# A change to a kernel

A Trainium2 kernel in raw Bass. Each change is traced through the code before it is run; then its result is given, and at the end why.

## The inputs

From the reference program:

~~~python
D_MODEL = 1024
BATCH = 1
SEQ = 256
DEPTH = 1
HEAD_DIM = 64
N_HEADS_MOBA = 8
N_HEADS_FOX = 8
MOBA_WIDTH = N_HEADS_MOBA * HEAD_DIM
FOX_WIDTH = N_HEADS_FOX * HEAD_DIM
MIX_WIDTH = MOBA_WIDTH + FOX_WIDTH
IN_WIDTH = 3 * MOBA_WIDTH + 3 * FOX_WIDTH + N_HEADS_FOX
MOBA_BLOCK = 256
MOBA_TOPK = 3
MOBA_QCHUNK = 64
FOX_QBLOCK = 128
N_BUCKETS = 32
MAX_DISTANCE = 128
N_MEM = 256
XATTN_HEADS = 4
XATTN_HEAD_DIM = D_MODEL // XATTN_HEADS
PEER_HEADS = 8
PEER_NKEYS = 128
PEER_N_EXPERTS = PEER_NKEYS * PEER_NKEYS
PEER_TOPK = 16
PEER_DKEY = 128
PEER_TOKEN_CHUNK = 128
EPS = 1e-6
NEG_INF = -1e30
kernel_name = "hymba_moba_fox_peer_layer"
_drawn_inputs = setup_inputs
def setup_inputs(seed: int = 0) -> dict:
    key = jax.random.key(seed)
    ks = jax.random.split(key, 24)
    nrm = lambda k, shape, s: jax.random.normal(k, shape, jnp.float32) * s
    gain = lambda k, shape: 1.0 + 0.01 * jax.random.normal(k, shape, jnp.float32)
    L = DEPTH
    return {
        "x": nrm(ks[0], (BATCH, SEQ, D_MODEL), 1.0),
        "mem": nrm(ks[1], (BATCH, N_MEM, D_MODEL), 1.0),
        "norm_mix": gain(ks[2], (L, D_MODEL)),
        "w_in": nrm(ks[3], (L, D_MODEL, IN_WIDTH), D_MODEL ** -0.5),
        "b_forget": 2.0 + 0.1 * jax.random.normal(ks[4], (L, N_HEADS_FOX), jnp.float32),
        "rel_bias": nrm(ks[5], (N_BUCKETS, N_HEADS_MOBA), 0.5),
        "g_moba_out": gain(ks[6], (L, MOBA_WIDTH)),
        "g_fox_out": gain(ks[7], (L, FOX_WIDTH)),
        "w_out": nrm(ks[8], (L, MIX_WIDTH, D_MODEL), MIX_WIDTH ** -0.5),
        "norm_xattn": gain(ks[9], (L, D_MODEL)),
        "norm_mem": gain(ks[10], (L, D_MODEL)),
        "w_xq": nrm(ks[11], (L, D_MODEL, D_MODEL), D_MODEL ** -0.5),
        "w_xk": nrm(ks[12], (L, D_MODEL, D_MODEL), D_MODEL ** -0.5),
        "w_xv": nrm(ks[13], (L, D_MODEL, D_MODEL), D_MODEL ** -0.5),
        "w_xo": nrm(ks[14], (L, D_MODEL, D_MODEL), D_MODEL ** -0.5),
        "norm_ffn": gain(ks[15], (L, D_MODEL)),
        "w_peer_query": nrm(ks[16], (L, D_MODEL, PEER_HEADS * PEER_DKEY), D_MODEL ** -0.5),
        "peer_subkeys_1": nrm(ks[17], (L, PEER_HEADS, PEER_NKEYS, PEER_DKEY // 2), (PEER_DKEY // 2) ** -0.5),
        "peer_subkeys_2": nrm(ks[18], (L, PEER_HEADS, PEER_NKEYS, PEER_DKEY // 2), (PEER_DKEY // 2) ** -0.5),
        "peer_expert_down": nrm(ks[19], (L, PEER_N_EXPERTS, D_MODEL), D_MODEL ** -0.5),
        "peer_expert_up": nrm(ks[20], (L, PEER_N_EXPERTS, D_MODEL), PEER_HEADS ** -0.5),
        "norm_final": gain(ks[21], (D_MODEL,)),
    }
def setup_inputs(seed=0):
    import zlib
    import numpy as np
    out = dict(_drawn_inputs(seed))
    spreads = {}
    factors = {'norm_mix': 3.129,
     'g_moba_out': 5.164,
     'g_fox_out': 5.415,
     'norm_xattn': 8.0,
     'norm_mem': 8.0,
     'norm_ffn': 35.944,
     'norm_final': 30.019}
    for name, (base, spread) in spreads.items():
        noise = np.random.default_rng([zlib.crc32(name.encode()), seed]).standard_normal(out[name].shape)
        drawn = base * np.exp(spread * noise) if base else spread * noise
        out[name] = __import__('jax').numpy.asarray(drawn.astype(out[name].dtype))
    for name, factor in factors.items():
        out[name] = (out[name] * factor).astype(out[name].dtype)
    return out
~~~

## The kernel

This version passes the check below. Parts that the changes do not touch are left out, as marked.

~~~python
import math
from contextlib import ExitStack
import numpy as np
import concourse.bass as bass
from concourse import mybir
P = 128
D = 1024
SEQ = 256
T = SEQ // P
M = 256
KC = D // P
HD = 64
NH = 8
BLK = 512
XH_N, XHD = 4, 256
PH, PK = 8, 16
# ... lines 17 to 23 left out
NS = 6
NB = 4
LAG = 4
SPT = PH * PK
# ... lines 28 to 42 left out
def hybrid_layer(nc, A, out, bias_scratch):
    f32, i32, u32, f32r = mybir.dt.float32, mybir.dt.int32, mybir.dt.uint32, mybir.dt.float32r
    ALU, ACT, AX = mybir.AluOpType, mybir.ActivationFunctionType, mybir.AxisListType
# ... lines 46 to 55 left out
    def half_job(q):
        name, b, i = halves[q]
        return {"w_xk": ("mK", b, i), "w_xv": ("mV", b, i), "w_in": ("winv" if i == 0 else "wina", b, i)}[name]
    def HN_of(st):
        return HN[({"mK": "w_xk", "mV": "w_xv"}[st[0]], st[1], st[2])]
    def quarters(name, t, i):
        return [(name, t, i, part) for part in range(4)]
    def high(q):
        return [("high", q, 0)] if q < len(halves) else []
    def low(q):
        return [("low", q, 0)] if q < len(halves) else []
    def head(t, h):
        return ([("PT", t, h)], [("S", t, h + 2)] if h + 2 < 2 * NH else [], [("O", t, h - 1)] if h else [])
    def whole_head(t, h):
        return sum(head(t, h), [])
    W_HALVES = 12
    main = [("root_h", 0, 0), ("scale_h", 0, 0), ("root_h", 1, 0), ("scale_h", 1, 0), ("gains", 0, 0),
# ... lines 73 to 83 stand in the diff
    for h in range(2 * NH):
        pt, s_next, o_before = head(0, h)
        now = fill[:1] if h % 4 == 3 else fill[:2]
        fill = fill[len(now):]
        ended = [HN_of(st) for st in now if st[3] == 3]
        main += now[:1] + pt + s_next + late + now[1:] + o_before
        main += [st for q in ended for st in high(q + 2)]
        late = [st for q in ended for st in low(q + 2)]
        main += {6: [("skT", 0, 0), ("skT", 0, 1)], 9: [("o_out", 0, 0), ("o_root", 0, 0), ("o_scale", 0, 0)],
                 13: [("oT", 0, 0)]}.get(h, [])
    main += late + [("O", 0, 2 * NH - 1), ("o_out", 0, 1), ("o_root", 0, 1)]
    wout, xq = [quarters("wout", 0, b) for b in range(2)], [quarters("xq", 0, b) for b in range(2)]
    last = quarters(*half_job(len(halves) - 1))
# ... lines 97 to 129 stand in the diff
            if products and isinstance(at, tuple):
                own += [(i, st + (part,)) for part, when in enumerate(at) if when == n]
            elif products:
                own += [(i, st + (None,))] if at == n else []
            else:
                last = at[-1] if isinstance(at, tuple) else at
                own += [(i, st)] if (last if st[0] in OWN else last + LAG) == n else []
        own.sort(key=lambda e: (e[1][0] in ("xPT",), e[0]))
        return [st for _, st in own]
    def block_heads(t, b):
        return range(1 if t == 0 and b == 0 else 4 * b, 4 * b + 4)
    TOP_AT = {3: "keys", 5: "sums", 7: "experts"}
# ... lines 142 to 150 left out
    VN = {key: n for n, key in enumerate(v_jobs)}
    AN = {key: n for n, key in enumerate(a_jobs)}
    ctx = ExitStack()
    with ctx:
# ... lines 155 to 169 left out
        XH = sb("x_and_h", [P, T, 2, D])
        SG = sb("scaled_gffn", [P, 2, D])
# ... lines 172 to 175 left out
        X = [XH[:, t, 0, :] for t in range(T)]
        HTpage = [XH[:, t, 1, :] for t in range(T)]
        HT = [h.rearrange("p (c x) -> p c x", c=KC) for h in HTpage]
        KM = sb("mem_k", [P, KC, M])
        VM = sb("mem_v", [P, 2, D])
        XS = SG[:, 0, :]
        XQ = XS[:, :].rearrange("p (c x) -> p c x", c=KC)
        gffn = SG[:, 1, :]
        ident = sb("ident", [P, P])
# ... lines 185 to 198 left out
        stat = sb("stat", [P, 16])
        eps = sb("eps", [P, 1])
        nmx = sb("neg_max", [P, 2])
        xnmx = sb("x_neg_max", [P, 2])
# ... lines 203 to 209 left out
        tv = sb("top_vals", [P, PK])
# ... lines 211 to 216 left out
        tneg = sb("top_neg", [P, 1])
        texp = sb("top_exp", [P, PK])
        tsum = sb("top_sum", [P, 1])
# ... lines 220 to 222 left out
        dots = sb("dots", [P, NS])
        gel = sb("gelu", [P, NS])
# ... lines 225 to 228 left out
        sc = Ssb[:, 1, :].rearrange("p (a x) -> p a x", a=2)
# ... lines 230 to 260 left out
        YP = [y, v_pair]
        HP = [hp, a_pair]
        v_full, v_free = sem("v_full"), sem("v_free")
        a_full, a_free = sem("a_full"), sem("a_free")
        m_full, m_free, m_added = sem("m_full"), sem("m_free"), sem("m_added")
# ... lines 266 to 275 left out
        xs_done = sem("xs_done")
# ... lines 277 to 282 left out
        xmax, xp = sem("xmax"), sem("xp")
        top_in, top_exp, idx_ready, gate_ready = sem("top_in"), sem("top_e"), sem("idx_ready"), sem("gate_ready")
        row_in = [sem(f"row_in{i}") for i in range(NS)]
        dot_done, gelu_done, diag_done, up_used = (sem("dot_done"), sem("gelu_done"), sem("diag_done"),
                                                   sem("up_used"))
        dve_ch = sem("dve_ch")
        w_done, hp_ready, top_ch = sem("w_done"), sem("hp_ready"), sem("top_ch")
# ... lines 290 to 294 left out
        def full(key):
            if key in MN:
                return m_full, MN[key] + 1
            return (v_full, VN[key] + 1) if key in VN else (a_full, AN[key] + 1)
        def freed(key):
            if key in MN:
                by_vector = key[0] == "wout"
                return (m_added if by_vector else m_free,
                        len([k for k in m_jobs[:MN[key] + 1] if (k[0] == "wout") == by_vector]))
            return (v_free, VN[key] + 1) if key in VN else (a_free, AN[key] + 1)
        roots = [st for st in ordered if st[0] in ("root_m", "root_h", "o_root", "root_x", "root_p")]
# ... lines 306 to 317 stand in the diff
        def load_gain(engine, r):
            name, lo, n = (("norm_mix", 0, 8), ("g_moba_out", 8, 4), ("g_fox_out", 12, 4), ("norm_xattn", 16, 8),
                           ("norm_mem", 24, 8))[r]
            engine.dma_start(grow[lo:lo + n, :], A[name][0].rearrange("(k p) -> k p", p=P)).then_inc(ld_gain, 16)
        @block.sync
        def _(sp):
            def used_up(name, b):
                if name == "w_out":
                    return full(("wout", 1, b))
# ... lines 327 to 334 left out
            for t in range(T):
                sp.dma_start(X[t], A["x"][0, t * P:(t + 1) * P, :]).then_inc(ld_x[t], 16)
# ... lines 337 to 350 left out
            sp.wait_ge(a_free, AN[("bias", 0, 0)] + 1)
# ... lines 352 to 369 left out
            sp.dma_start(gffn[:, :], A["norm_ffn"][0:1, :].broadcast_to([P, D])).then_inc(ld_gffn, 16)
            load_block("w_xq", 0)
            load_block("w_xq", 1)
            sp.wait_ge(*full(("mV", 1, 1)))
            load_block("w_xo", 0)
# ... lines 375 to 381 stand in the diff
                .then_inc(ld_gfin, 16)
            for t in range(T):
                sp.wait_ge(out_ready, t + 1)
                sp.dma_start(out[0, t * P:(t + 1) * P, :], YS[t]).then_inc(out_done, 16)
            sp.wait_ge(out_done, 16 * T)
        @block.gpsimd
        def _(pool):
            def link(ins, n):
                ins.then_inc(pool_ch, 1)
                pool.wait_ge(pool_ch, n)
            link(pool.memset(ident[:], 0.0), 1)
# ... lines 393 to 401 left out
            for n in range(T * SPT):
                H, k = n // PK, n % PK
                if k == 0:
                    pool.wait_ge(idx_ready, H + 1)
                if n == NB:
                    pool.wait_ge(a_full, AN[("wq", 0, 0)] + 1)
                if n >= NS:
                    pool.wait_ge(up_used, n - NS + 1)
                pool.indirect_dma_start(ROWS[n % NS], None, expert_rows,
                                        bass.IndirectOffsetOnAxis(ap=IDX[:, H % 3, k:k + 1], axis=0))\
                    .then_inc(row_in[n % NS], 16)
        @block.scalar
        def _(act):
            for r in (4, 0, 3):
                load_gain(act, r)
# ... lines 417 to 426 stand in the diff
            def job(key):
                act.wait_ge(*full(key))
                return bank_of(key)
            def step(name, t, i):
                key = (name, t, i)
                if name == "top":
                    top_softmax(0)
                if name == "root_m":
                    act.wait_ge(ld_mem[i], 16)
                    root(key, MEM[i], hp[:, :], D)
# ... lines 437 to 439 left out
                elif name == "bias":
                    src = job(key)
                    act.copy(brow, src[0:NH, 0:FDIST]).then_inc(a_free, 1)
# ... lines 443 to 450 left out
                elif name == "m_parts":
                    act.wait_ge(v_free, VN[("memT", t, 1)] + 1)
                    act.copy(MH_r[:, t, :], M_whole[:, t, :]).then_inc(mh_ready, 1)
                elif name == "h_high":
                    act.wait_ge(v_free, VN[("hT", t, 1)] + 1)
                    act.copy(HH_r[:, t, :], H_whole[:, t, :]).then_inc(hh_ready, 1)
                elif name == "high":
# ... lines 458 to 462 left out
                    act.copy(WH_r[t % 2], half_block(t, W)).then_inc(high_ready, 1)
                elif name == "sqrt_table":
                    nc.scalar.activation(stat[:, 15:16], eps[:, 0:1], ACT.Sqrt)
                elif name == "f_parts":
                    act.wait_ge(ld_wf, 32)
                    act.copy(wfh[:, :, :], wf[:, :, :]).then_inc(hh_ready, 1)
                elif name == "fsum":
                    act.wait_ge(fz, 1)
                    nc.scalar.activation(small[:, 2, :], small[:, 2, :], ACT.Exp).then_inc(fe, 1)
# ... lines 472 to 483 left out
                elif name == "S":
                    n, nk = SN[(t, i)], (t + 1) * P
                    act.wait_ge(v_free, VN[key] + 1)
# ... lines 487 to 489 left out
                    nc.scalar.activation(Pr[:, n % 2, 0:nk], Ssb[:, n % 2, 0:nk], ACT.Exp,
                                         bias=nmx[:, n % 2:n % 2 + 1], scale=-1.0,
                                         accum_out=rsum[:, t, i:i + 1]).then_inc(p_ready, 1)
                elif name == "PT":
                    src, n, nk = job(key), SN[(t, i)], (t + 1) * P
                    act.copy(PT[:, n % 2, 0:nk], src[:, 0:nk]).then_inc(a_free, 1)
                elif name == "o_root":
# ... lines 497 to 502 stand in the diff
                    src = job(key)
                    act.mul(XQ[:, 4 * i:4 * i + 4, :], src[:, :].rearrange("p (c x) -> p c x", c=4),
                            XHD ** -0.5).then_inc(freed(key)[0], 1)
                elif name == "xS":
                    n = t * XH_N + i
# ... lines 508 to 537 stand in the diff
                    lo, hi = hs[0], hs[-1] + 1
                    act.copy(dst[:, lo:hi, i % 2, :], src[:, (lo - 4 * b) * NKEY:(hi - 4 * b) * NKEY]
# ... lines 540 to 551 stand in the diff
                nc.scalar.activation(wgt[:, i:i + 1], gel[:, i:i + 1], ACT.Copy, scale=GATE[:, H % 3, k:k + 1])\
                    .then_inc(w_done, 1)
                act.wait_ge(w_done, n + 1)
                nc.scalar.activation(diag[:, i, :], ident[:, :], ACT.Copy, scale=wgt[:, i:i + 1])\
                    .then_inc(diag_done, 1)
            for st in whole(main, 3):
                step(*st)
            for n in range(T * SPT):
                weight(n)
                if n < SPT:
                    for st in after_slot(n, False):
# ... lines 563 to 565 left out
                if n == SPT + NB:
                    act.wait_ge(up_used, SPT)
                    root(("root_y", 0, 0), YP[0][:, :], HTpage[0], D)
            nc.scalar.activation(stat[:, 15:16], eps[:, 0:1], ACT.Sqrt)
            act.wait_ge(up_used, T * SPT)
            root(("root_y", 1, 0), YP[1][:, :], HTpage[1], D)
        @block.vector
        def _(dve):
            chain = [0]
            def link(ins):
                ins.then_inc(dve_ch, 1)
                chain[0] += 1
                dve.wait_ge(dve_ch, chain[0])
            def job(key):
                dve.wait_ge(*full(key))
                return bank_of(key)
            def rstd(key):
                dve.wait_ge(sq_done, SQ[key])
                c = col(*key)
                link(nc.vector.reciprocal(stat[:, c:c + 1], stat[:, c:c + 1]))
                return stat[:, c:c + 1]
            def gained(key, half, dst, c0):
                src = job(key)
                gain = gcol[:, c0 + 4 * half:c0 + 4 * half + 4].unsqueeze(2).broadcast_to([P, 4, P])
                nc.vector.tensor_tensor(dst[:, 4 * half:4 * half + 4, :],
                                        src[:, :].rearrange("p (c x) -> p c x", c=4),
                                        gain, ALU.mult).then_inc(v_free, 1)
            def step(name, t, i):
                key = (name, t, i)
                if name == "top":
# ... lines 596 to 601 stand in the diff
                    nc.vector.tensor_copy(gcol[:, :], src[:, 0:32]).then_inc(v_free, 1)
                    dve.wait_ge(v_free, VN[key] + 1)
                elif name == "scale_m":
                    r = rstd(("root_m", 0, i))
                    nc.vector.tensor_scalar(MEM[i], MEM[i], r, None, ALU.mult).then_inc(xs_done, 1)
                elif name == "scale_h":
                    r = rstd(("root_h", t, 0))
                    nc.vector.tensor_scalar(V[:, t, :], X[t], r, None, ALU.mult).then_inc(xs_done, 1)
                elif name == "memT":
# ... lines 611 to 629 left out
                elif name == "skT":
                    src = job(key)
                    nc.vector.tensor_copy(skT[:, 4 * i:4 * i + 4, :], src[:, :].rearrange("p (c x) -> p c x", c=4))\
                        .then_inc(v_free, 1)
                elif name == "forget":
                    src = job(key)
                    nc.vector.tensor_scalar(small[:, 0, :], src[0:NH, 0:SEQ], bf[:, 0:1], None, ALU.add)\
                        .then_inc(v_free, 1)
                    dve.wait_ge(v_free, VN[key] + 1)
# ... lines 639 to 649 left out
                elif name == "winv":
                    src, b = job(key), t
                    if b in (2, 5):
                        nc.vector.tensor_copy(V[:, :, (b // 3) * BLK:(b // 3) * BLK + HC],
                                              src[:, :].rearrange("p (t c) -> p t c", t=T)).then_inc(v_free, 1)
                    else:
                        dst = (Q if b % 3 == 0 else K)[:, :, (b // 3) * 4:(b // 3) * 4 + 2, :]
                        nc.vector.tensor_scalar(dst.rearrange("p t c x -> p c t x"),
                                                src[:, :].rearrange("p (c t x) -> p c t x", c=2, t=2),
                                                HD ** -0.5 if b % 3 == 0 else 1.0, None, ALU.mult)\
                            .then_inc(v_free, 1)
                elif name == "S":
# ... lines 662 to 669 left out
                    nc.vector.tensor_tensor_reduce(out=Ssb[:, n % 2, 0:nk], in0=src[:, 0:nk], in1=add,
                                                   scale=-1.0, scalar=3e38, op0=ALU.add, op1=ALU.min,
                                                   accum_out=nmx[:, n % 2:n % 2 + 1]).then_inc(v_free, 1)
                elif name == "o_out":
                    own = slice(i * NH, (i + 1) * NH)
# ... lines 675 to 677 left out
                    nc.vector.tensor_tensor(
                        HTpage[t][:, i * BLK:(i + 1) * BLK].rearrange("p (h x) -> p h x", h=NH),
                        y[:, i * BLK:(i + 1) * BLK].rearrange("p (h x) -> p h x", h=NH),
                        rinv[:, t, own].unsqueeze(2).broadcast_to([P, NH, HD]),
                        ALU.mult).then_inc(o_raw, 1)
                elif name == "o_scale":
                    r = rstd(("o_root", t, i))
                    part = HTpage[t][:, i * BLK:(i + 1) * BLK]
                    nc.vector.tensor_scalar(part, part, r, None, ALU.mult).then_inc(xs_done, 1)
                elif name == "oT":
                    gained(key, i, HT[t], 8)
                elif name in ("wout", "xo"):
# ... lines 690 to 705 stand in the diff
                    link(nc.vector.reciprocal(xinv[:, n % 2:n % 2 + 1], xsum[:, n % 2:n % 2 + 1]))
                    nc.vector.tensor_scalar(XPr[:, n % 2, :], XPr[:, n % 2, :], xinv[:, n % 2:n % 2 + 1], None,
                                            ALU.mult).then_inc(xp, 1)
                elif name == "xO":
# ... lines 710 to 720 stand in the diff
                top_n[0] += 1
                return top_n[0]
            def after(k):
                dve.wait_ge(top_ch, k)
            def top_keys(scores):
                top_n[0] = 0
                after(t_mark(nc.vector.tensor_copy(sc[:, :, :].rearrange("p a x -> p (a x)"), scores)))
                for rnd in range(2):
                    lo = 8 * rnd
                    m = [t_mark(nc.vector.max(kv[:, s, lo:lo + 8], sc[:, s, :])) for s in range(2)]
                    for s in range(2):
                        after(m[s])
                        last = t_mark(nc.vector.max_index(ku[:, s, lo:lo + 8], kv[:, s, lo:lo + 8], sc[:, s, :]))
                    if rnd == 0:
                        for s in range(2):
                            last = t_mark(nc.vector.match_replace(sc[:, s, :], kv[:, s, 0:8], sc[:, s, :], -3e38))
                    after(last)
                t_mark(nc.vector.tensor_copy(kf[:, :, :], ku[:, :, :]))
# ... lines 739 to 745 stand in the diff
                    last = t_mark(nc.vector.max_index(pos[:, lo:lo + 8], tv[:, lo:lo + 8], cand[:, :]))
# ... lines 747 to 753 stand in the diff
                after(t_mark(nc.vector.tensor_copy(pabf[:, :, :], pab[:, :, :])))
                for s in range(2):
                    last = t_mark(nc.vector.tensor_tensor(
                        hot[:, s, :, :], pabf[:, s, :].unsqueeze(2).broadcast_to([P, PK, PK]),
                        iota16[:, :].unsqueeze(1).broadcast_to([P, PK, PK]), ALU.is_equal))
                after(last)
                for s in range(2):
                    last = t_mark(nc.vector.tensor_tensor(
                        hot[:, s, :, :], hot[:, s, :, :],
                        kf[:, s, :].unsqueeze(1).broadcast_to([P, PK, PK]), ALU.mult))
                after(last)
                after(t_mark(nc.vector.tensor_reduce(picked[:, :, :], hot[:, :, :, :], AX.X, ALU.add)))
                nc.vector.scalar_tensor_tensor(out=IDX[:, H3, :], in0=picked[:, 0, :], scalar=float(NKEY),
                                               in1=picked[:, 1, :], op0=ALU.mult, op1=ALU.add).then_inc(idx_ready, 1)
                dve.wait_ge(top_exp, H + 1)
                after(t_mark(nc.vector.reciprocal(tinv[:, :], tsum[:, :])))
                ins = nc.vector.tensor_scalar(GATE[:, H3, :], texp[:, :], tinv[:, 0:1], None, ALU.mult)
                ins.then_inc(gate_ready, 1)
                dve.sem_clear(top_ch)
            def top_part(part, H, H3, scores):
# ... lines 774 to 780 stand in the diff
                return SALL[H // PH][:, (H % PH) * 2 * NKEY:(H % PH + 1) * 2 * NKEY]
            def dot(n):
                i = n % NS
                dve.wait_ge(row_in[i], 16 * (n // NS + 1))
                nc.vector.tensor_tensor_reduce(out=ROWS[i][:, 0:D], in0=HP[n // SPT][:, :], in1=ROWS[i][:, 0:D],
                                               scale=1.0, scalar=0.0, op0=ALU.mult, op1=ALU.add,
# ... lines 787 to 793 stand in the diff
                nc.vector.scalar_tensor_tensor(out=YS[t], in0=rows, scalar=r, in1=gfin,
                                               op0=ALU.mult, op1=ALU.mult).then_inc(out_ready, 1)
            for st in whole(main, 3):
                step(*st)
            scores_from = {1: ("sc", 0, 1), 4: ("sc", 0, 3), PH: ("sc", 1, 1), PH + 4: ("sc", 1, 3)}
            for n in range(T * SPT):
                H = n // PK
                if n == SPT:
                    start_second()
                if n % SPT == 0:
                    dve.wait_ge(hp_ready, n // SPT + 1)
# ... lines 805 to 808 left out
                if H + 1 < T * PH:
                    part = TOP_AT.get(n % PK)
                    if part == "keys" and H + 1 in scores_from:
                        dve.wait_ge(a_free, AN[scores_from[H + 1]] + 1)
# ... lines 813 to 817 left out
        def _(pe):
            def bank_for(key):
                before = MN if key in MN else VN if key in VN else AN
                jobs = m_jobs if key in MN else v_jobs if key in VN else a_jobs
                if before[key] >= 2:
                    pe.wait_ge(*freed(jobs[before[key] - 2]))
                return bank_of(key)
# ... lines 825 to 827 left out
            def transposes(key, rows, half):
                bank = bank_for(key)
                for c in range(4):
                    k = 4 * half + c
                    ins = nc.tensor.transpose(bank[:, c * P:(c + 1) * P], rows[:, k * P:(k + 1) * P], ident[:, :])
                ins.then_inc(full(key)[0], 1)
            def product(bank, lo, n, lhs, rhs, chunks=KC, some=None):
                for k in some or range(chunks):
                    ins = nc.tensor.matmul(bank[:, lo:lo + n], lhs(k), rhs(k), start=(k == 0), stop=(k == chunks - 1))
                return ins
# ... lines 838 to 851 left out
            def half_product(bank, q, high, low, rows, part=None):
# ... lines 853 to 855 left out
                some = range(KC) if part is None else range(4 * (part % 2), 4 * (part % 2) + 4)
# ... lines 857 to 864 left out
            def quarter(part):
                return range(4) if part is None else range(part, part + 1)
            def step(name, t, i, part=None):
                key = (name, t, i)
                begins, ends = part in (None, 0), part in (None, 3)
                if name == "gains":
                    pe.wait_ge(id_ready, 1)
                    pe.wait_ge(ld_gain, 16 * 5)
                    bank = bank_for(key)
                    nc.tensor.transpose(bank[:, 0:32], grow[:, :], ident[0:32, 0:32]).then_inc(v_full, 1)
                elif name == "memT":
                    pe.wait_ge(xs_done, XN[("scale_m", 0, t)])
                    transposes(key, MEM[t], i)
                elif name == "hT":
                    pe.wait_ge(xs_done, XN[("scale_h", t, 0)])
# ... lines 880 to 883 left out
                elif name == "bias":
                    pe.wait_ge(ld_rel, 32)
                    bank = bank_for(key)
# ... lines 887 to 896 left out
                elif name == "forget":
                    pe.wait_ge(hl_ready, T + 1)
                    bank = bank_for(key)
# ... lines 900 to 905 left out
                elif name == "S":
                    if SN[(t, i)] == 0:
                        pe.wait_ge(a_free, AN[("wina", 5, 1)] + 1)
                        pe.wait_ge(v_free, VN[("winv", 5, 0)] + 1)
                        pe.wait_ge(nc_ready, 1)
                    nk = (t + 1) * P
                    bank = bank_for(key)
# ... lines 913 to 919 left out
                elif name == "PT":
                    n = SN[(t, i)]
                    pe.wait_ge(p_ready, n + 1)
                    bank = bank_for(key)
# ... lines 924 to 937 left out
                elif name == "oT":
                    pe.wait_ge(xs_done, XN[("o_scale", t, i)])
                    transposes(key, HTpage[t], i)
                elif name == "wout":
                    w, bank = wblk("w_out", i), bank_of(key)
                    if begins:
                        weights("w_out", i)
                        bank_for(key)
                    for c in quarter(part):
                        if c in (0, 2):
                            pe.wait_ge(*freed(("oT", t, c // 2)))
                        ins = product(bank, 0, BLK, lambda k: HT[t][:, k, :], lambda k: w[:, k, :],
                                      some=range(2 * c, 2 * c + 2))
# ... lines 951 to 958 stand in the diff
                        weights("w_xq", i)
                        pe.wait_ge(v_free, VN[("xT", t, 1)] + 1)
                        bank_for(key)
                    for c in quarter(part):
                        ins = product(bank, c * P, P, lambda k: w[:, k, c * P:(c + 1) * P], lambda k: HT[t][:, k, :])
                    if ends:
                        ins.then_inc(full(key)[0], 1)
                elif name == "xS":
                    pe.wait_ge(*freed(("xq", t, i // 2)))
                    pe.wait_ge(*freed(("mK", i // 2, i % 2)))
                    bank = bank_for(key)
                    product(bank, 0, M, lambda j: XQ[:, 2 * i + j, :], lambda j: KM[:, 2 * i + j, :], 2)\
                        .then_inc(a_full, 1)
                elif name == "xPT":
                    n = t * XH_N + i
                    pe.wait_ge(xp, n + 1)
                    bank = bank_for(key)
# ... lines 976 to 979 left out
                elif name == "xO":
                    pe.wait_ge(a_free, AN[("xPT", t, i)] + 1)
                    pe.wait_ge(*freed(("mV", i // 2, i % 2)))
                    bank = bank_for(key)
# ... lines 984 to 988 left out
                elif name == "xo":
                    w, bank = wblk("w_xo", i), vb[VN[key] % 2]
                    if begins:
                        weights("w_xo", i)
                        pe.wait_ge(v_free, VN[("xO", t, XH_N - 1)] + 1)
                        bank_for(key)
                    for c in quarter(part):
                        ins = product(bank, 0, BLK, lambda k: XQ[:, k, :], lambda k: w[:, k, :],
                                      some=range(2 * c, 2 * c + 2))
# ... lines 998 to 1009 stand in the diff
                    if begins:
                        if early:
# ... lines 1012 to 1021 stand in the diff
                        ins.then_inc(a_full, 1)
                elif name in ("sc", "sc_first"):
                    quad, lo = i // 2, (i % 2) * HD
                    pe.wait_ge(a_free, AN[("wq" if name == "sc" else "wq_first", t, quad)] + 1)
                    bank = bank_for(key)
                    for h in block_heads(t, quad) if name == "sc" else range(1):
                        hh = h - 4 * quad
# ... lines 1029 to 1038 stand in the diff
                for b in range(2):
                    ins = nc.tensor.matmul(YP[t][:, b * BLK:(b + 1) * BLK], diag[:, i, :],
                                           ROWS[i][:, D + b * BLK:D + (b + 1) * BLK], start=False,
                                           stop=n % SPT == SPT - 1)
                ins.then_inc(up_used, 1)
            for st in main:
                step(*st)
# ... lines 1046 to 1052 stand in the diff
                        step(*st)
INPUTS = ["x", "mem", "norm_mix", "w_in", "b_forget", "rel_bias", "g_moba_out", "g_fox_out", "w_out", "norm_xattn",
          "norm_mem", "w_xq", "w_xk", "w_xv", "w_xo", "norm_ffn", "w_peer_query", "peer_subkeys_1",
          "peer_subkeys_2", "peer_expert_down", "peer_expert_up", "norm_final"]
# ... lines 1057 to 1066 left out
    for key, a in arrays.items():
# ... lines 1068 to 1073 left out
~~~

## The check

Each version is built for the chip and then run in the instruction-level simulator with its race detector on. The run must end, and the outputs must be finite and agree with the reference within bounds. A version can fail by a data race, a semaphore race, a deadlock, NaN or inf, wrong values, a read of memory that it has not written, or a refusal by the build. The simulator fills memory that was never written with NaN and refuses most reads of bytes that still belong to an earlier tile.

## Change 1, to the kernel above

~~~diff
--- before.py
+++ after.py
@@ -73,11 +73,13 @@
             ("hT", 0, 0), ("hT", 0, 1), ("h_high", 0, 0), ("hT", 1, 0), ("hT", 1, 1), ("high", 0, 0), ("h_high", 1, 0),
             ("h_low", 0, 0), ("low", 0, 0), ("h_low", 1, 0), ("high", 1, 0), ("low", 1, 0), ("bias", 0, 0),
             ("f_parts", 0, 0)]
-    beside = {2: [("root_m", 0, 0), ("scale_m", 0, 0)], 3: [("memT", 0, 0), ("memT", 0, 1)],
-              4: [("m_parts", 0, 0), ("root_m", 0, 1), ("scale_m", 0, 1)], 5: [("memT", 1, 0), ("memT", 1, 1)],
-              6: [("m_parts", 1, 0), ("forget", 0, 0)], 8: [("fsum", 0, 0)]}
+    beside = {1: ([("root_m", 0, 0)], [("scale_m", 0, 0)]), 2: ([("memT", 0, 0), ("memT", 0, 1)], []),
+              3: ([("root_m", 0, 1)], [("m_parts", 0, 0), ("scale_m", 0, 1)]),
+              4: ([("memT", 1, 0), ("memT", 1, 1)], []), 5: ([], [("m_parts", 1, 0)]),
+              6: ([], [("forget", 0, 0)]), 8: ([], [("fsum", 0, 0)])}
     for q in range(W_HALVES):
-        main += [half_job(q)] + (high(q + 2) + beside.get(q, []) + low(q + 2) if q < W_HALVES - 1 else [])
+        early, late = beside.get(q, ([], []))
+        main += [half_job(q)] + (high(q + 2) + early + low(q + 2) + late if q < W_HALVES - 1 else [])
     fill = sum([quarters(*half_job(q)) for q in range(W_HALVES, len(halves) - 1)], [])
     main += [("S", 0, 0), ("S", 0, 1)] + high(W_HALVES + 1)
     late = low(W_HALVES + 1)
@@ -97,33 +99,34 @@
     main += wout[0][:2] + [("S", 1, 0)] + wout[1][:2] + [("S", 1, 1), ("o_scale", 0, 1), ("oT", 0, 1)]
     main += head(1, 0)[0] + head(1, 0)[1] + wout[0][2:3] + whole_head(1, 1) + wout[0][3:] + whole_head(1, 2)
     main += wout[1][2:3] + whole_head(1, 3) + wout[1][3:]
-    main += [("root_x", 0, 0)] + last[:1] + whole_head(1, 4) + last[1:2] + [("scale_x", 0, 0)] + last[2:]
-    main += [("xT", 0, 0), ("xT", 0, 1)]
+    main += last[:1] + [("xT", 0, 0)] + last[1:2] + [("xT", 0, 1), ("root_x", 0, 0)]
     for part in range(4):
-        main += xq[0][part:part + 1] + whole_head(1, 5 + part)
-    main += xq[1][:1] + [("xS", 0, 0)] + xq[1][1:2] + [("xS", 0, 1), ("xnorm", 0, 0)] + whole_head(1, 9)
+        main += xq[0][part:part + 1] + whole_head(1, 4 + part) + (last[part:part + 1] if part > 1 else [])
+        main += [("rstd_x", 0, 0)] if part == 1 else []
+    main += xq[1][:1] + [("xS", 0, 0)] + xq[1][1:2] + [("xS", 0, 1), ("xnorm", 0, 0)] + whole_head(1, 8)
     main += xq[1][2:3] + [("xPT", 0, 0), ("xnorm", 0, 1)] + xq[1][3:] + [("xPT", 0, 1), ("xO", 0, 0)]
-    main += whole_head(1, 10) + [("xS", 0, 2), ("xO", 0, 1)] + whole_head(1, 11)
+    main += whole_head(1, 9) + [("xS", 0, 2), ("xO", 0, 1)] + whole_head(1, 10) + whole_head(1, 11)
     main += [("xS", 0, 3), ("xnorm", 0, 2)] + whole_head(1, 12) + [("xPT", 0, 2), ("xnorm", 0, 3)] + whole_head(1, 13)
     main += [("xPT", 0, 3), ("xO", 0, 2)] + whole_head(1, 14) + [("xO", 0, 3)] + whole_head(1, 15)
     main += [("O", 1, 2 * NH - 1)]
     main += [("o_out", 1, 0), ("o_root", 1, 0), ("o_out", 1, 1), ("o_root", 1, 1), ("o_scale", 1, 0), ("o_scale", 1, 1)]
-    main += [("xo", 0, 0), ("oT", 1, 0), ("oT", 1, 1), ("xo", 0, 1), ("root_p", 0, 0), ("y_start", 0, 0)]
     rest = [quarters("wout", 1, b) for b in range(2)]
-    main += rest[0][:1] + [("scale_p", 0, 0), ("pT", 0, 0), ("pT", 0, 1), ("start", 0, 0), ("wq_first", 0, 0),
-                           ("sc_first", 0, 0), ("sc_first", 0, 1), ("top", 0, 0)]
-    main += rest[0][1:] + rest[1] + [("wq", 0, 0), ("sc", 0, 0), ("sc", 0, 1)]
+    main += [("xo", 0, 0), ("oT", 1, 0), ("xg", 0, 0), ("oT", 1, 1), ("xo", 0, 1), ("xg", 0, 1), ("pT", 0, 0)]
+    main += rest[1][:1] + [("square_p", 0, 0), ("pT", 0, 1), ("start", 0, 0), ("wq_first", 0, 0), ("y_start", 0, 0),
+                           ("sc_first", 0, 0), ("sc_first", 0, 1), ("root_p", 0, 0), ("top", 0, 0), ("y_start", 0, 1)]
+    main += rest[1][1:] + [("wq", 0, 0), ("sc", 0, 0), ("sc", 0, 1)] + rest[0]
     slots = [((0, 1, 3, 4), ("wq", 0, 1)), (8, ("sc", 0, 2)), (9, ("sc", 0, 3)),
-             (13, ("root_x", 1, 0)), (15, ("scale_x", 1, 0)), (17, ("xT", 1, 0)), (17, ("xT", 1, 1)),
-             ((22, 24, 26, 28), ("xq", 1, 0)), ((30, 32, 34, 36), ("xq", 1, 1))]
+             (11, ("xT", 1, 0)), (11, ("xT", 1, 1)), (13, ("root_x", 1, 0)), (16, ("rstd_x", 1, 0)),
+             ((19, 21, 23, 25), ("xq", 1, 0)), ((27, 29, 31, 33), ("xq", 1, 1))]
     for h in range(XH_N):
-        slots += [(40 + 5 * h, ("xS", 1, h)), (45 + 5 * h, ("xnorm", 1, h)), (47 + 5 * h, ("xPT", 1, h)),
-                  (52 + 5 * h, ("xO", 1, h))]
-    slots += [((72, 74, 76, 78), ("xo", 1, 0)), ((80, 82, 84, 86), ("xo", 1, 1)), (90, ("root_p", 1, 0)),
-              (92, ("scale_p", 1, 0)), (94, ("pT", 1, 0)), (94, ("pT", 1, 1)), ((99, 101, 103, 105), ("wq", 1, 0)),
-              (109, ("sc", 1, 0)), (110, ("sc", 1, 1)), ((112, 114, 116, 118), ("wq", 1, 1)),
+        slots += [(37 + 5 * h, ("xS", 1, h)), (42 + 5 * h, ("xnorm", 1, h)), (44 + 5 * h, ("xPT", 1, h)),
+                  (49 + 5 * h, ("xO", 1, h))]
+    slots += [((69, 71, 73, 75), ("xo", 1, 0)), ((77, 79, 81, 83), ("xo", 1, 1)), (85, ("xg", 1, 0)),
+              (88, ("xg", 1, 1)), (89, ("square_p", 1, 0)), (90, ("pT", 1, 0)), (90, ("pT", 1, 1)),
+              (91, ("root_p", 1, 0)), (95, ("rstd_p", 1, 0)), ((97, 99, 101, 103), ("wq", 1, 0)),
+              (108, ("sc", 1, 0)), (109, ("sc", 1, 1)), ((111, 113, 115, 117), ("wq", 1, 1)),
               (122, ("sc", 1, 2)), (123, ("sc", 1, 3))]
-    OWN = ("root_x", "scale_x", "xnorm", "root_p", "scale_p")
+    OWN = ("root_x", "rstd_x", "xnorm", "xg", "square_p", "root_p", "rstd_p")
     def after_slot(n, products):
         own = []
         for i, (at, st) in enumerate(slots):
@@ -306,12 +309,14 @@
         roots += [("root_y", 0, 0), ("root_y", 1, 0)]
         SQ = {key: n + 1 for n, key in enumerate(roots)}
         scales = [st for st in whole(main, 3) + [st for _, st in slots]
-                  if st[0] in ("scale_m", "scale_h", "o_scale", "scale_x", "scale_p")]
+                  if st[0] in ("scale_m", "scale_h", "o_scale", "xg")]
         XN = {key: n + 1 for n, key in enumerate(scales)}
         SN = {key[1:]: n for n, key in enumerate(st for st in main if st[0] == "S")}
         def col(name, t, i):
             return {"root_m": i, "root_h": 2 + t, "o_root": 4 + 2 * t + i, "root_x": 8 + 2 * t,
                     "root_p": 9 + 2 * t, "root_y": 12 + t}[name]
+        def rms(name, t):
+            return stat[:, col(name, t, 0):col(name, t, 0) + 1]
         MEM = [MEMS[:, 0, m, :] for m in range(2)]
         MEMT = [MEMS[:, 1, m, :].rearrange("p (c x) -> p c x", c=KC) for m in range(2)]
         block = ctx.enter_context(nc.Block())
@@ -375,7 +380,7 @@
             load_block("w_xo", 1)
             sp.dma_start(wq_early, A["w_peer_query"][0].rearrange("(k p) c -> p k c", p=P)[:, :, 0:BLK])\
                 .then_inc(ld_early, 16)
-            for b in range(2):
+            for b in (1, 0):
                 load_block("w_peer_query", b)
             sp.wait_ge(v_full, VN[("xo", 1, 0)] + 1)
             sp.dma_start(gfin, A["norm_final"].rearrange("(a d) -> a d", a=1).broadcast_to([P, D]))\
@@ -417,10 +422,15 @@
             act.wait_ge(eps_ready, 1)
             nc.scalar.activation(stat[:, 15:16], eps[:, 0:1], ACT.Sqrt)
             norm_n = [0]
-            def root(key, src, junk, width):
+            def square(key, src, junk):
                 norm_n[0] += 1
                 n = col(*key)
                 nc.scalar.activation(junk, src, ACT.Square, accum_out=stat[:, n:n + 1]).then_inc(sum_done, 1)
+            def root(key, src, junk, width):
+                square(key, src, junk)
+                root_of_sum(key, width)
+            def root_of_sum(key, width):
+                n = col(*key)
                 act.wait_ge(sum_done, norm_n[0])
                 nc.scalar.activation(stat[:, n:n + 1], stat[:, n:n + 1], ACT.Sqrt, bias=eps[:, 0:1],
                                      scale=1.0 / width).then_inc(sq_done, 1)
@@ -497,6 +507,7 @@
                     act.wait_ge(o_raw, 2 * t + i + 1)
                     root(key, HTpage[t][:, i * BLK:(i + 1) * BLK], QKVB[:, t, i * BLK:(i + 1) * BLK], BLK)
                 elif name == "root_x":
+                    act.wait_ge(*freed(("wout", t, 0)))
                     act.wait_ge(*freed(("wout", t, 1)))
                     root(key, X[t], XS[:, :], D)
                 elif name == "xq":
@@ -508,30 +519,30 @@
                     src = job(key)
                     act.wait_ge(xmax, n + 1)
                     nc.scalar.activation(XPr[:, n % 2, :], src[:, 0:M], ACT.Exp, bias=xnmx[:, n % 2:n % 2 + 1],
+                                         scale=rms("root_x", t),
                                          accum_out=xsum[:, n % 2:n % 2 + 1]).then_inc(a_free, 1)
                 elif name == "xPT":
                     src = job(key)
                     act.copy(XPT[:, i % 2, :], src[:, 0:M]).then_inc(a_free, 1)
+                elif name == "square_p":
+                    act.wait_ge(v_free, VN[("xo", t, 1)] + 1)
+                    square(("root_p", t, 0), X[t], XS[:, :])
                 elif name == "root_p":
-                    act.wait_ge(v_free, VN[("xo", t, 1)] + 1)
-                    root(key, X[t], XS[:, :], D)
+                    root_of_sum(key, D)
                 elif name == "pT":
                     src = job(key)
                     act.copy(HT[t][:, 4 * i:4 * i + 4, :], src[:, :].rearrange("p (c x) -> p c x", c=4))\
                         .then_inc(a_free, 1)
-                elif name == "start":
-                    act.wait_ge(xs_done, XN[("scale_p", 0, 0)])
-                    act.copy(HP[0][:, :], XS[:, :]).then_inc(hp_ready, 1)
                 elif name in ("wq", "wq_first"):
                     src = job(key)
-                    if t == 0:
-                        act.wait_ge(hp_ready, 1)
                     hs = block_heads(t, i) if name == "wq" else range(1)
                     lo, hi = hs[0], hs[-1] + 1
                     act.copy(QR[t][:, lo:hi, :], src[:, (lo - 4 * i) * P:(hi - 4 * i) * P]
                              .rearrange("p (c x) -> p c x", x=P)).then_inc(a_free, 1)
                 elif name in ("sc", "sc_first"):
                     src = job(key)
+                    if t == 0:
+                        act.wait_ge(hp_ready, 1)
                     dst = SALL[t].rearrange("p (h s x) -> p h s x", s=2, x=NKEY)
                     b = i // 2
                     hs = block_heads(t, b) if name == "sc" else range(1)
@@ -540,12 +551,13 @@
                              .rearrange("p (h x) -> p h x", x=NKEY)).then_inc(a_free, 1)
             def top_softmax(H):
                 act.wait_ge(top_in, H + 1)
-                nc.scalar.activation(texp[:], tv[:], ACT.Exp, bias=tneg[:, 0:1], accum_out=tsum[:, 0:1])\
+                nc.scalar.activation(texp[:], tv[:], ACT.Exp, bias=tneg[:, 0:1], scale=rms("root_p", H // PH),
+                                     accum_out=tsum[:, 0:1])\
                     .then_inc(top_exp, 1)
             def weight(n):
                 i, H, k = n % NS, n // PK, n % PK
                 act.wait_ge(dot_done, n + 1)
-                nc.scalar.activation(gel[:, i:i + 1], dots[:, i:i + 1], ACT.Gelu).then_inc(gelu_done, 1)
+                nc.scalar.activation(gel[:, i:i + 1], dots[:, i:i + 1], ACT.Gelu, scale=rms("root_p", n // SPT)).then_inc(gelu_done, 1)
                 act.wait_ge(gelu_done, n + 1)
                 if k == 0:
                     act.wait_ge(gate_ready, H + 1)
@@ -596,6 +608,8 @@
                     dve.wait_ge(io_ready, 1)
                     dve.wait_ge(a_free, AN[("sc_first", 0, 1)] + 1)
                     for part in TOP_AT.values():
+                        if part == "sums":
+                            rstd(("root_p", 0, 0))
                         top_part(part, 0, 0, static_scores(0))
                 if name == "gains":
                     src = job(key)
@@ -690,16 +704,17 @@
                     src = job(key)
                     part = X[t][:, i * BLK:(i + 1) * BLK]
                     nc.vector.tensor_tensor(part, src[:, :], part, ALU.add).then_inc(freed(key)[0], 1)
-                elif name == "scale_x":
-                    r = rstd(("root_x", t, 0))
-                    nc.vector.tensor_scalar(XS[:, :], X[t], r, None, ALU.mult).then_inc(xs_done, 1)
+                elif name == "rstd_x":
+                    rstd(("root_x", t, 0))
+                elif name == "rstd_p":
+                    rstd(("root_p", t, 0))
                 elif name == "xT":
                     gained(key, i, HT[t], 16)
                 elif name == "xS":
                     n = t * XH_N + i
-                    src = job(key)
-                    nc.vector.tensor_reduce(xnmx[:, n % 2:n % 2 + 1], src[:, 0:M], AX.X,
-                                            ALU.max, negate=True).then_inc(xmax, 1)
+                    src, m = job(key), xnmx[:, n % 2:n % 2 + 1]
+                    link(nc.vector.tensor_reduce(m, src[:, 0:M], AX.X, ALU.max, negate=True))
+                    nc.vector.tensor_scalar(m, m, rms("root_x", t), None, ALU.mult).then_inc(xmax, 1)
                 elif name == "xnorm":
                     n = t * XH_N + i
                     dve.wait_ge(a_free, AN[("xS", t, i)] + 1)
@@ -710,11 +725,14 @@
                     src = job(key)
                     nc.vector.tensor_copy(XQ[:, 2 * i:2 * i + 2, :],
                                           src[:, 0:2 * P].rearrange("p (c x) -> p c x", c=2)).then_inc(v_free, 1)
-                elif name == "scale_p":
-                    r = rstd(("root_p", t, 0))
+                elif name == "xg":
+                    own = slice(i * BLK, (i + 1) * BLK)
                     dve.wait_ge(ld_gffn, 16)
-                    nc.vector.scalar_tensor_tensor(out=XS[:, :], in0=X[t], scalar=r, in1=gffn[:, :],
-                                                   op0=ALU.mult, op1=ALU.mult).then_inc(xs_done, 1)
+                    nc.vector.tensor_tensor(HTpage[t][:, own], X[t][:, own], gffn[:, own], ALU.mult)\
+                        .then_inc(xs_done, 1)
+                elif name == "start":
+                    dve.wait_ge(*freed(("xq", 0, 1)))
+                    nc.vector.tensor_tensor(HP[0][:, :], X[0], gffn[:, :], ALU.mult).then_inc(hp_ready, 1)
             top_n = [0]
             def t_mark(ins):
                 ins.then_inc(top_ch, 1)
@@ -739,7 +757,7 @@
                 cv = cand[:, :].rearrange("p (a b) -> p a b", a=PK)
                 after(t_mark(nc.vector.tensor_tensor(cv, kv[:, 0, :].unsqueeze(2).broadcast_to([P, PK, PK]),
                                                      kv[:, 1, :].unsqueeze(1).broadcast_to([P, PK, PK]), ALU.add)))
-            def top_sums():
+            def top_sums(H):
                 for rnd in range(2):
                     lo = 8 * rnd
                     after(t_mark(nc.vector.max(tv[:, lo:lo + 8], cand[:, :])))
@@ -747,7 +765,8 @@
                     if rnd == 0:
                         last = t_mark(nc.vector.match_replace(cand[:, :], tv[:, 0:8], cand[:, :], -3e38))
                     after(last)
-                nc.vector.tensor_scalar(tneg[:, 0:1], tv[:, 0:1], -1.0, None, ALU.mult).then_inc(top_in, 1)
+                nc.vector.tensor_scalar(tneg[:, 0:1], tv[:, 0:1], -1.0, rms("root_p", H // PH), ALU.mult, ALU.mult)\
+                    .then_inc(top_in, 1)
             def top_experts(H, H3):
                 t_mark(nc.vector.tensor_scalar(pab[:, 0, :], pos[:, :], 4, None, ALU.logical_shift_right))
                 after(t_mark(nc.vector.tensor_scalar(pab[:, 1, :], pos[:, :], 15, None, ALU.bitwise_and)))
@@ -774,7 +793,7 @@
                 if part == "keys":
                     top_keys(scores)
                 elif part == "sums":
-                    top_sums()
+                    top_sums(H)
                 elif part == "experts":
                     top_experts(H, H3)
             def static_scores(H):
@@ -787,7 +806,7 @@
                                                accum_out=dots[:, i:i + 1]).then_inc(dot_done, 1)
             def start_second():
                 dve.wait_ge(a_free, len(a_jobs))
-                nc.vector.tensor_copy(HP[1][:, :], XS[:, :]).then_inc(hp_ready, 1)
+                nc.vector.tensor_tensor(HP[1][:, :], X[1], gffn[:, :], ALU.mult).then_inc(hp_ready, 1)
             def finish(t, rows):
                 r = rstd(("root_y", t, 0))
                 dve.wait_ge(ld_gfin, 16)
@@ -951,8 +970,8 @@
                     if ends:
                         ins.then_inc(full(key)[0], 1)
                 elif name == "xT":
-                    pe.wait_ge(xs_done, XN[("scale_x", t, 0)])
-                    transposes(key, XS, i)
+                    pe.wait_ge(*freed(("wout", t, i)))
+                    transposes(key, X[t], i)
                 elif name == "xq":
                     w, bank = wblk("w_xq", i), bank_of(key)
                     if begins:
@@ -998,12 +1017,12 @@
                     if ends:
                         ins.then_inc(v_full, 1)
                 elif name == "pT":
-                    pe.wait_ge(xs_done, XN[("scale_p", t, 0)])
-                    transposes(key, XS, i)
+                    pe.wait_ge(xs_done, XN[("xg", t, i)])
+                    transposes(key, HTpage[t], i)
                 elif name == "y_start":
                     pe.wait_ge(v_free, VN[("xo", t, 1)] + 1)
                     pe.wait_ge(o_raw, 2 * T)
-                    y_start(t)
+                    y_start(t, i)
                 elif name in ("wq", "wq_first"):
                     early = t == 0 and i == 0
                     w, bank = wq_early if early else wblk("w_peer_query", i), ab[AN[key] % 2]
@@ -1012,10 +1031,14 @@
                             pe.wait_ge(ld_early, 16)
                         else:
                             weights("w_peer_query", i)
+                        pe.wait_ge(*freed(("pT", t, 0 if name == "wq_first" else 1)))
+                        bank_for(key)
+                    if name == "wq_first":
+                        product(bank, 0, P, lambda k: w[:, k, 0:P], lambda k: HT[t][:, k, :], some=range(4))
                         pe.wait_ge(*freed(("pT", t, 1)))
-                        bank_for(key)
-                    for c in quarter(part):
-                        if name == "wq" and 4 * i + c in block_heads(t, i) or name == "wq_first" and c == 0:
+                        ins = product(bank, 0, P, lambda k: w[:, k, 0:P], lambda k: HT[t][:, k, :], some=range(4, KC))
+                    for c in quarter(part) if name == "wq" else []:
+                        if 4 * i + c in block_heads(t, i):
                             ins = product(bank, c * P, P, lambda k: w[:, k, c * P:(c + 1) * P],
                                           lambda k: HT[t][:, k, :])
                     if ends:
@@ -1029,10 +1052,9 @@
                         ins = nc.tensor.matmul(bank[:, hh * NKEY:(hh + 1) * NKEY], QR[t][lo:lo + HD, h, :],
                                                skT[lo:lo + HD, h, :], start=True, stop=True)
                     ins.then_inc(a_full, 1)
-            def y_start(t):
-                for b in range(2):
-                    nc.tensor.matmul(YP[t][:, b * BLK:(b + 1) * BLK], ident[:, :], X[t][:, b * BLK:(b + 1) * BLK],
-                                     start=True, stop=False)
+            def y_start(t, b):
+                nc.tensor.matmul(YP[t][:, b * BLK:(b + 1) * BLK], ident[:, :], X[t][:, b * BLK:(b + 1) * BLK],
+                                 start=True, stop=False)
             def up(n):
                 i, t = n % NS, n // SPT
                 pe.wait_ge(diag_done, n + 1)
@@ -1046,7 +1068,8 @@
             for n in range(T * SPT):
                 if n == SPT:
                     pe.wait_ge(v_free, len(v_jobs))
-                    y_start(1)
+                    for b in range(2):
+                        y_start(1, b)
                 up(n)
                 if n < SPT:
                     for st in after_slot(n, True):
~~~

### Trace

1. Hunks, in order.
- Schedule, input phase: `beside` is split into early and late parts; memory steps move around `low(q + 2)`.
- Schedule, tail: `last`, the quarters of the last half job (`mV`,1,1), is split around `xT` and `xq[0]`. `root_x` moves later, `scale_x` becomes `rstd_x`, `scale_p` becomes `xg` and `rstd_p`, and `square_p` is split out of `root_p`. `rest[1]` now precedes `rest[0]`, and the slots are renumbered.
- `scales` now counts `xg`; `rms` is a [P,1] view of `stat`.
- SP loads `w_peer_query` blocks as (1, 0).
- ACT: `root` is split into `square` and `root_of_sum`; `root_x` gains a wait. The xS Exp, top Exp and Gelu take `scale=rms(...)`. `start` leaves ACT, and the `hp_ready` wait moves from wq to sc.
- DVE: `rstd` inside top; `rstd_x`, `rstd_p`, `xg`, `start`; xS negates the maximum and scales it; `top_sums(H)`; `start_second` multiplies.
- PE: xT transposes X, pT transposes `HTpage`, `y_start` is split, `wq_first` is split in K.

2. Input phase. `root_m`(0,0) still precedes `scale_m`, which precedes `memT`, which precedes `m_parts`. The late list of q=3 puts `m_parts`(0) after `root_m`(0,1). ACT waits for `v_free` of `memT`(0,1), issued at q=2. No wait points forward, so no cycle appears here.

3. `xT` now reads X directly. Does wout(t,i) finish its add first? `pe.wait_ge(*freed(("wout", t, i)))` waits for DVE's add on that 512-column half, and chunks 4i..4i+3 are exactly that half. The result goes through `gained` into `HT[t]`. Earlier PE reads of `HT[t]` by wout precede the transposes in PE program order, and matmuls complete in order. That ordering holds for both halves.

4. Deferred rms. DVE runs `rstd` with `link`, so its reciprocal is complete before the xS multiply by `rms("root_x", t)`. ACT sees the multiply through `xmax`, which follows the reciprocal. For the second normalization, `rstd(("root_p", 0, 0))` precedes `top_sums`, whose `top_in` gates `top_softmax`. For t=1, `rstd_p` at slot 95 lies well before head 8. The factor is positive, so the unscaled maximum and top-k order remain correct. The [P,1] scale operands are legal, since an ACTIVATE takes per-partition scale and bias.

5. `square_p` writes XS, which is also XQ. It waits for `v_free` of xo(t,1), after PE's last XQ read. `norm_n` then equals its own sum count at `root_of_sum`, with no other square between slots 89 and 91.

6. `xg` and pT. `xg`(0,0) writes `HTpage[0]` columns 0..511 after xo(0,0)'s add, and PE's xq reads of `HT[0]` are long finished. ACT's pT(0,0) copy writes the same half only after its transposes complete. `wq_first` waits for pT half 0 for chunks 0..3, then half 1 for 4..7. These handoffs are ordered.

7. `start` writes `HP[0]` on DVE. `root_m` used `hp` long before. The new wait `freed(("xq", 0, 1))` covers ACT's last read of the shared pair if the m banks lie there; bank placement is left out. The first sc copy waits for `hp_ready`, and DVE reaches `start` without needing sc. No cycle results.

8. `rest[1]` first: wout(1,1) ends before wout(1,0). Both are consumed in that order by DVE. SP's reversed load order matches, and the early block serves wq(0,0). `root_x` waits for both frees explicitly, which fits the swap.

9. Now `last` beside `xq[0]`. The printed order is last0, xT, last1, xT, root_x, then xq00 part 0, head 4, xq00 part 1, head 5, rstd_x, xq00 part 2, head 6, last2, xq00 part 3, head 7, last3, then xq01 part 0. So mV(1,1) begins before xq(0,0) and ends after it. Before the change, `last[2:]` was finished before xq began. Does any counter assume one order for both start and end?

10. Both appear to be m jobs: heads run v and a jobs between their parts, and `freed` handles m jobs consumed by ACT and by vector. A full means `m_full` at MN + 1. A free means a count of non-wout entries in `m_jobs[:MN[key] + 1]`. The construction of `m_jobs` is in lines left out, so both orders need testing.

11. Suppose order of completion: wout00, wout01, xq00, mV11, xq01. The banks alternate, mV11 waits for wout01 and xq00 waits for wout00. Counts then agree and nothing breaks.

12. Suppose order of first parts: mV11 is k, xq00 is k+1, xq01 is k+2. PE's first `m_full` increment comes from xq00 part 3, giving k+1, and last3 gives k+2. SP's `full(("mV", 1, 1))` is k+1, so it is already met before last3 has read w_xv. That gate for loading `w_xo` block 0 no longer means what it says.

13. Continuing that case on ACT, which runs `whole(main, 3)`: xq00's copy comes first and waits for k+2, so it is late but safe. Its `m_free` increment gives f+1. PE at xq01 calls `bank_for`, whose job two earlier is mV11, freed at f+1. The wait passes on xq00's increment. ACT still has PT(1,7) and S(1,9) before it evacuates mV11, while PE begins xq01 in that same bank k % 2. Nothing orders that write with the pending read. The memory page warns that two engines in one bank and quadrant collide.

14. Could that case deadlock instead? PE needs PT(1,6), already copied before xq00 on ACT, and S(1,9) needs only a v bank freed by DVE. PE reaches last3, so ACT's k+2 is met. It is a race rather than a hang.

15. Which order is printed evidence for? `whole` takes a part argument, and every visible call for consumers passes 3. `scales` is built from `whole(main, 3)` plus slots, whereas `roots` uses a separate list named `ordered`; a distinct list makes sense chiefly if it is ordered by part 0. `bank_for` is also called at `begins`. This is inference, not a closing line.

16. Weighing: the rms, X, `HTpage` and `hp_ready` paths close. The fault to expect is xq(0,1) writing the bank of mV(1,1) before ACT has read it, with the early `w_xo` load beside it; both are unordered accesses. It rests on `m_jobs` following first parts, which the printed lines favour without proving. The forecast is a data race, with a pass as the alternative if jobs follow last parts.

Verdict before the run: it fails with a data race (chance of passing: 42 in 100).

### Result

The version failed with a data race.

~~~text
PsumBankConflict: PSUM bank conflict (core 0): PE WRITE(h_psum) and the earlier Activation READ(h_psum) both use PSUM bank 7, partitions 0-31, and nothing orders them: the earlier instruction is Activation instruction #111 and engine PE is only synchronized with Activation instructions through #108.
Prior Instruction I-1432 : ACT TensorCopy wait:S[m_full]>=10 out=[dt.float32@mem_v_set+768:[[2048, 128], [1024, 2], [1, 256]]] in=[dt.float32@h_psum_set+512:[[1024, 128], [1, 512]]]  update:S[m_free]++1
Current Instruction I-6278 :  PE Matmult wait:S[m_free]>=8 out=[dt.float32@h_psum_set+512:[[1024, 128], [1, 128]]] in=[dt.float32@x_and_h_set+1024:[[4096, 128], [1, 128]], dt.float32@weights_set+12288:[[24576, 128], [1, 128]]] start_tensor_calc=True stop_tensor_calc=False tile_size=(128, 128) tile_position=(0, 0) 
~~~

## Trying a fix

Step 13 found it: `m_free>=8` is xq(0,1)'s wait for mV(1,1), whose copy waits for `m_full>=10`; xq(0,0)'s increment satisfies it. Finish mV(1,1) before xq(0,0), mending step 12's load gate too. Separately, `xg` lacks a wait for its xo add.

~~~diff
--- before.py
+++ after.py
@@ -102,5 +102,5 @@
     main += last[:1] + [("xT", 0, 0)] + last[1:2] + [("xT", 0, 1), ("root_x", 0, 0)]
     for part in range(4):
-        main += xq[0][part:part + 1] + whole_head(1, 4 + part) + (last[part:part + 1] if part > 1 else [])
+        main += (last[part:part + 1] if part > 1 else []) + xq[0][part:part + 1] + whole_head(1, 4 + part)
         main += [("rstd_x", 0, 0)] if part == 1 else []
     main += xq[1][:1] + [("xS", 0, 0)] + xq[1][1:2] + [("xS", 0, 1), ("xnorm", 0, 0)] + whole_head(1, 8)
@@ -729,4 +729,5 @@
                     own = slice(i * BLK, (i + 1) * BLK)
                     dve.wait_ge(ld_gffn, 16)
+                    dve.wait_ge(v_free, VN[("xo", t, i)] + 1)
                     nc.vector.tensor_tensor(HTpage[t][:, own], X[t][:, own], gffn[:, own], ALU.mult)\
                         .then_inc(xs_done, 1)
~~~

mV(1,1) now starts and ends before xq(0,0) on PE, and ACT copies it first, so `m_full` 10 and `m_free` 8 belong to it. `xg` likewise waits for the DVE add that produced its half of `X[t]`, as `gains` waits for its own copy; that increment is already issued, so no cycle arises. The remaining risk is a fault in the renumbered slots or the left-out bank placement. Chance of passing: 70 in 100.

The patched version passed the check.

The run confirms that the reordered finish removes the bank conflict, and the patched version was not run on a chip. It cures the fault and gives up head 7 between xq(0,0)'s last part and the end of mV(1,1). The forecast's "starts and ends before xq(0,0)" is false: xq(0,0) begins before `last[2:3]`, and only its last part follows mV(1,1)'s last part. No run tested the `xg` wait alone, so its need is unproven.

## Why change 1 failed

A wait for a count stands for a job only if no job outside the count can add its 1 before the wait and ahead of a counted one. The rule comes from the code: `full` and `freed` take their counts from the order of `m_jobs`, while each producer and each consumer adds a bare 1. Before the change `last[2:]` stood ahead of the first xq part, so the order of starts and the order of finishes were one.

A chip would be harmed too: PE can overwrite columns that ACT has not read, and the Trainium skill's PSUM page says that colliding accesses raise an error and that colliding reads mostly return wrong data (not run).

The trace in hindsight. The forecast was right, by the right cause. Step 13 decided it, on the order of starts that step 12 supposes.

Step 6 is false at "These handoffs are ordered": `xg` reads the half of X that the xo add has written on DVE, with no wait on that add, and xg(0,1) follows its add directly. The Trainium skill's VectorE page says program order does not make this safe. It is a likely second fault that no run showed, and step 16 is false with it where it counts the `HTpage` path closed; the patched version adds the wait.

Steps 10 to 15 rested on the unseen `m_jobs`. The message settles them for first-part order; step 11's case is void. No run showed the early `w_xo` load of steps 12 and 16 to be a fault: `load_block` and the placement of the weight blocks are left out. The patched version restores its gate, since last3 gives the tenth `m_full`. Step 7's bank placement is nearly settled: the message puts both m jobs in `h_psum`, which is most likely the tensor `hp`, though its declaration is not printed.

To carry over. When jobs that share one counted semaphore are interleaved anew, check each wait: every increment that it does not count must be ordered after the wait, or after the increments that it counts.
